# A change to a kernel

A Trainium2 kernel in Tile. Each change is traced through the code before it is run; then its result is given, and at the end why.

## The inputs

From the reference program:

~~~python
D_MODEL = 1024
BATCH = 1
SEQ = 1024
DEPTH = 1
MEM_LEN = 256
FOX_HEADS = 8
FOX_HEAD_DIM = 64
DSA_HEADS = 8
DSA_HEAD_DIM = 64
IDX_HEADS = 8
IDX_DIM = 64
MEM_HEADS = 4
MEM_HEAD_DIM = 128
BRANCH_WIDTH = 512
N_BRANCHES = 3
D_FF = 2816
ROPE_THETA = 10000.0
Q_BLOCK = 128
TOPK_MAX = 256
EPS = 1e-6
SPLIT_SIZES = (
    BRANCH_WIDTH, BRANCH_WIDTH, BRANCH_WIDTH,
    FOX_HEADS,
    BRANCH_WIDTH, DSA_HEAD_DIM, DSA_HEAD_DIM,
    IDX_HEADS * IDX_DIM, IDX_DIM, IDX_HEADS,
    BRANCH_WIDTH,
    N_BRANCHES * D_MODEL,
)
SPLIT_POINTS = tuple(int(v) for v in np.cumsum(SPLIT_SIZES)[:-1])
D_IN = int(sum(SPLIT_SIZES))
kernel_name = "hybrid_fox_dsa_mem_macaron"
_drawn_inputs = setup_inputs
def setup_inputs(seed: int = 0) -> dict:
    key = jax.random.key(seed)
    ks = jax.random.split(key, 24)
    f32 = jnp.float32
    def w(k, shape, fan_in):
        return jax.random.normal(k, shape, f32) * fan_in ** -0.5
    def gain(k, shape):
        return 1.0 + 0.02 * jax.random.normal(k, shape, f32)
    L = DEPTH
    return {
        "x": jax.random.normal(ks[0], (BATCH, SEQ, D_MODEL), f32),
        "mem": jax.random.normal(ks[1], (BATCH, MEM_LEN, D_MODEL), f32),
        "positions": jnp.broadcast_to(jnp.arange(SEQ, dtype=jnp.int32), (BATCH, SEQ)),
        "ffn1_norm": gain(ks[2], (L, D_MODEL)),
        "ffn1_w_gate": w(ks[3], (L, D_MODEL, D_FF), D_MODEL),
        "ffn1_w_up": w(ks[4], (L, D_MODEL, D_FF), D_MODEL),
        "ffn1_w_down": w(ks[5], (L, D_FF, D_MODEL), D_FF),
        "mix_norm": gain(ks[6], (L, D_MODEL)),
        "mem_norm": gain(ks[7], (L, D_MODEL)),
        "w_in": w(ks[8], (L, D_MODEL, D_IN), D_MODEL),
        "b_forget": 3.0 + 0.5 * jax.random.normal(ks[9], (L, FOX_HEADS), f32),
        "fox_q_norm": gain(ks[10], (L, FOX_HEAD_DIM)),
        "fox_k_norm": gain(ks[11], (L, FOX_HEAD_DIM)),
        "dsa_q_norm": gain(ks[12], (L, DSA_HEAD_DIM)),
        "dsa_k_norm": gain(ks[13], (L, DSA_HEAD_DIM)),
        "mem_q_norm": gain(ks[14], (L, MEM_HEAD_DIM)),
        "mem_k_norm": gain(ks[15], (L, MEM_HEAD_DIM)),
        "w_mem_kv": w(ks[16], (L, D_MODEL, 2 * BRANCH_WIDTH), D_MODEL),
        "w_branch": w(ks[17], (L, N_BRANCHES, BRANCH_WIDTH, D_MODEL), BRANCH_WIDTH),
        "w_out": w(ks[18], (L, D_MODEL, D_MODEL), D_MODEL),
        "ffn2_norm": gain(ks[19], (L, D_MODEL)),
        "ffn2_w_gate": w(ks[20], (L, D_MODEL, D_FF), D_MODEL),
        "ffn2_w_up": w(ks[21], (L, D_MODEL, D_FF), D_MODEL),
        "ffn2_w_down": w(ks[22], (L, D_FF, D_MODEL), D_FF),
    }
def setup_inputs(seed=0):
    import zlib
    import numpy as np
    out = dict(_drawn_inputs(seed))
    spreads = {}
    factors = {'ffn1_norm': 5.7,
     'mix_norm': 6.339,
     'mem_norm': 8.0,
     'fox_q_norm': 8.0,
     'fox_k_norm': 8.0,
     'dsa_q_norm': 8.0,
     'dsa_k_norm': 8.0,
     'mem_q_norm': 8.0,
     'mem_k_norm': 8.0,
     'ffn2_norm': 7.286}
    for name, (base, spread) in spreads.items():
        noise = np.random.default_rng([zlib.crc32(name.encode()), seed]).standard_normal(out[name].shape)
        drawn = base * np.exp(spread * noise) if base else spread * noise
        out[name] = __import__('jax').numpy.asarray(drawn.astype(out[name].dtype))
    for name, factor in factors.items():
        out[name] = (out[name] * factor).astype(out[name].dtype)
    return out
~~~

## The kernel

This version passes the check below. Parts that the changes do not touch are left out, as marked.

~~~python
import math
import numpy as np
import concourse.bass as bass
import concourse.tile as tile
from concourse import mybir
from concourse.masks import make_causal_mask, make_identity
F32 = mybir.dt.float32
F32R = mybir.dt.float32r
BF16 = mybir.dt.bfloat16
I32 = mybir.dt.int32
AF = mybir.ActivationFunctionType
OP = mybir.AluOpType
# ... lines 13 to 16 left out
S = 1024
# ... lines 18 to 22 left out
MEM = 256
EPS = 1e-6
BIG = 1e30
TAKEN = -3e38
C_FQ, C_FK, C_FV, C_FF = 0, 512, 1024, 1536
C_DQ, C_DK, C_IQ, C_IK, C_MQ, C_G = 1544, 2056, 2184, 2696, 2768, 3280
class _Engine:
    def __init__(self, flow, eng, name):
        self._f, self._e, self._n = flow, eng, name
    def __getattr__(self, op):
        fn = getattr(self._e, op)
        def call(*a, **k):
            out = k.get("out", a[0] if a else None)
            n = 1
            for d in out.shape[1:]:
                n *= d
            self._f.charge(self._n, self._cost(op, n, a, k))
            return fn(*a, **k)
        return call
    def _cost(self, op, n, a, k):
        if self._n == "PE":
            dt = a[2].dtype
            if op == "transpose":
                return 0.00085 * n
# ... lines 47 to 52 stand in the diff
            return 0.06 + 0.0022 * n
        if "accum_out" in k:
            return 0.15 + 0.0012 * n
        if op == "reciprocal":
            return 0.07 + 0.0064 * n
        if op in ("tensor_copy", "tensor_scalar", "tensor_scalar_mul", "tensor_scalar_add", "memset"):
            return 0.06 + 0.00055 * n
        return 0.06 + 0.00105 * n
class _Chain:
    def __init__(self, gen, deps=(), start=0.0):
        self.gen, self.deps, self.t, self.done, self.gate, self.n = gen, list(deps), start, False, None, 0
# ... lines 64 to 74 stand in the diff
        start = max(self.clk[eng], self.t + wait)
        self.clk[eng] = self.t = start + cost
        self.last = eng
    def sync(self):
        self.t = self.clk["PE"]
    def arrival(self):
        self.dma = max(self.dma, self.clk["PE"]) + 1.5
        return self.dma + 4.0
    def _step(self, c):
        self.t, self.last = max(c.t, *(d.t for d in c.deps)) if c.deps else c.t, None
        try:
            c.gate = None
            r = next(c.gen)
            c.n += 1
            if callable(r):
                c.gate, r = r, None
            c.t = self.t + self.margin if r is None else r
        except StopIteration:
            c.t, c.done = self.t, True
    def run(self, chains, width=3, filler=None, background=None, slack=0.0, pace=None, margin=0.0):
        self.margin = margin
        chains = list(chains)
        now = self.clk["PE"]
        for c in chains:
            c.t = max(c.t, now)
        while chains:
            chains = [c for c in chains if not c.done]
            if not chains:
                break
            if (background is not None and not background.done and background.t <= self.clk["PE"]
                    and self.clk["DVE"] <= self.clk["PE"] + self.LAG):
                self._step(background)
                continue
            ready = [c for c in chains[:width] if all(d.done for d in c.deps) and (c.gate is None or c.gate())]
            when = lambda c: max([c.t] + [d.t for d in c.deps])
            pick = next((c for c in ready if when(c) <= self.clk["PE"] + slack), None)
            if pick is None and filler is not None and not filler.done and (pace is None or pace()):
                filler.t = max(filler.t, 0.0)
                if filler.t <= self.clk["PE"] + slack:
                    pick = filler
            if pick is None:
                others = [c for c in (filler, background) if c is not None and not c.done]
                if ready:
                    pick = min(ready, key=when)
                elif others:
                    pick = min(others, key=when)
                else:
                    raise RuntimeError("chains wait for one another")
            self._step(pick)
        self.sync()
PACE, RESERVE = 4, 6
def trunk_layer_kernel(
    tc, x, mem, positions, ffn1_norm, ffn1_w_gate, ffn1_w_up, ffn1_w_down, mix_norm, mem_norm,
    w_in, b_forget, fox_q_norm, fox_k_norm, dsa_q_norm, dsa_k_norm, mem_q_norm, mem_k_norm,
    w_mem_kv, w_branch, w_out, ffn2_norm, ffn2_w_gate, ffn2_w_up, ffn2_w_down, out, dbg=None,
    phases=None,
# ... lines 131 to 137 stand in the diff
    def plain(ap):
        return ap.bitcast(F32) if ap.dtype == F32R else ap
    def load(o, i):
        nc.sync.dma_start(plain(o), plain(i))
    def store(o, i):
        nc.sync.dma_start(plain(o), plain(i))
    class Pool:
        def __init__(self, name, bufs, **kw):
            self._p = tc.alloc_tile_pool(name=name, bufs=bufs, reuse_waits="tile", **kw)
            self._sbuf = kw.get("space") is None
        def tile(self, shape, dtype, **kw):
            n = 1
            for d in shape[1:]:
                n *= d
            if self._sbuf and n * mybir.dt.size(dtype) >= 512:
                kw["align_bytes"] = 512
            return self._p.tile(shape, dtype, **kw)
        def release(self):
            self._p.release()
    def pool(name, bufs=1, **kw):
        return Pool(name, bufs, **kw)
    dram = tc.alloc_tile_pool(name="dram", bufs=1, space=DRAM)
    const = pool("const")
# ... lines 161 to 181 left out
    def split(high, low, v):
        A.copy(high, v)
# ... lines 184 to 186 left out
        more.update(pool=pool("wx"), wS=0, wH=0, wL=0)
    def slot(shape, dtype, tag):
        own = 2 if tag == "wS" else 3
        p = wp
        if more["pool"]:
            if more[tag] % 4 >= own:
                p = more["pool"]
            more[tag] += 1
        return p.tile(shape, dtype, tag=tag, name=tag, bufs=own if p is wp else 4 - own)
    def weights(src, shape, pool_=None, tag="w", bufs=4, factor=None):
        keep = fl.t, fl.last
        st = slot(shape, F32, "wS")
        for d, s in src if isinstance(src, list) else [(st, src)]:
            load(st[d] if isinstance(src, list) else d, s)
        if pool_ is None:
            wh, wl = slot(shape, F32R, "wH"), slot(shape, F32R, "wL")
        else:
            wh = pool_.tile(shape, F32R, tag=tag + "H", name="wH", bufs=bufs)
            wl = pool_.tile(shape, F32R, tag=tag + "L", name="wL", bufs=bufs)
        if factor is not None:
            V.tensor_mul(st, st, factor)
        split(wh, wl, st)
        fl.t, fl.last = keep
# ... lines 210 to 227 stand in the diff
        load(t, g[0].partition_broadcast(P))
        return t
    def normalise(tp, outs, rows, gain, tag="njunk", bufs=1):
        n = len(rows)
        v = tp.tile([P, n], F32, tag="nv", name="nv", bufs=3)
        for i, (out, row) in enumerate(zip(outs, rows)):
            junk = tp.tile([P, D], BF16, tag=tag, name="njunk", bufs=bufs) if out is row else out
            A.activation(junk, row, AF.Square, accum_out=v[:, i:i + 1])
        y = rsqrt_mean(tp, v, D)
        for i, (out, row) in enumerate(zip(outs, rows)):
            V.scalar_tensor_tensor(out, row, y[:, i:i + 1], gain, op0=OP.mult, op1=OP.mult)
    class Rows:
        def __init__(self, rp):
            self.rp = rp
            self.t = [rp.tile([P, 2, NK, 512], F32R, tag=f"u{c}", name=f"u{c}", bufs=1) for c in range(2)]
        def at(self, w, k, t0, n):
            return self.t[t0 // 512][:, w, k, t0 % 512:t0 % 512 + n]
        def half(self, w, i, t):
            return self.t[t // 4][:, w, 4 * i:4 * i + 4, t % 4 * P:(t % 4 + 1) * P]
        def again(self, c):
            t = self.rp.tile([P, 4, 2, S], F32R, tag=f"u{c}", name="o", bufs=1)
            return iter([(t[:, k, 0], t[:, k, 1]) for k in range(4)])
    def norm_rows(tp, row, gain, u, t, free=None, sq=None, **junk):
# ... lines 251 to 253 left out
        for c in range(2):
            pt = free("nT") if free else bank("nT")
            for k in range(4):
                T.transpose(pt[:, k * P:(k + 1) * P], sq[:, (4 * c + k) * P:(4 * c + k + 1) * P], ident)
# ... lines 258 to 261 left out
    def mm3(pt, terms, first, last, onto=False):
        n = len(terms)
        for i, (a, b) in enumerate(terms):
            T.matmul(pt, a, b, start=first and i == 0, stop=last and i == n - 1, skip_group_check=onto)
    class Block:
        def __init__(self, bp, srcs, ncols, bufs=5, tag="b", out=None):
            self.bp, self.srcs, self.ncols, self.bufs, self.tag, self.out = bp, srcs, ncols, bufs, tag, out
            self.ws, self.ready = [None] * len(srcs), [0.0] * len(srcs)
        def fetch(self, n=None):
            kper = 1024 // self.ncols
            for j in range(len(self.srcs) if n is None else min(n, len(self.srcs))):
                if self.ws[j] is None:
                    self.ws[j] = weights(self.srcs[j], [P, kper, self.ncols], self.bp, self.tag, self.bufs)
                    self.ready[j] = fl.arrival()
        def step(self, u, t, consume, after=None, last=True):
            self.fetch()
            if fl.clk["PE"] < self.ready[0]:
                yield self.ready[0]
            if after is not None:
# ... lines 281 to 283 left out
            for k in range(NK):
# ... lines 285 to 288 left out
                if after is not None and last and k % kper == kper - 1:
                    after.fetch(self.bufs - len(self.srcs) + k // kper + 1)
            yield from consume(t, pt)
# ... lines 292 to 309 left out
    class Combos:
# ... lines 311 to 332 left out
        def turned(self, row, get=bank):
            bs = []
            for c in range(2):
                pt = get("nT")
                for k in range(4):
                    T.transpose(pt[:, k * P:(k + 1) * P], row[:, (4 * c + k) * P:(4 * c + k + 1) * P], ident)
                bs.append(pt.rearrange("p (k t) -> p k t", k=4))
            return bs
        def parts(self, i, sl, v):
            hi, lo = self.high[i][:, :, sl], self.low[i][:, :, sl]
            A.copy(hi, v)
            V.tensor_sub(lo, v, hi.bitcast(F32))
        def first(self, t, row):
            sl = slice(t * P, (t + 1) * P)
            for i, b in zip((B11, B21), self.turned(row)):
                A.copy(self.raw[i][:, :, sl], b)
        def first_parts(self, t, row, get):
# ... lines 350 to 353 left out
            def rest():
                for i, b in bs:
                    A.copy(self.raw[i][:, :, sl], b)
            return rest
        def second(self, t, row):
            b12, b22 = self.turned(row)
            raw = {i: x[:, :, t * P:(t + 1) * P] for i, x in self.raw.items()}
            A.copy(raw[T1], b12)
            V.tensor_sub(raw[T3], b22, raw[T1])
            A.copy(raw[B22], b22)
# ... lines 364 to 373 left out
        def split(self, i, parts=1, only=None):
# ... lines 375 to 379 left out
            for k in range(0, 4, n) if only is None else only:
                A.copy(hi[:, k:k + n], raw[:, k:k + n])
                V.tensor_sub(lo[:, k:k + n], raw[:, k:k + n], hi[:, k:k + n].bitcast(F32))
        def left(self, shape, dtype):
            return self.lp.tile(shape, dtype, tag=f"t{T2}", name="left", bufs=1)
# ... lines 385 to 389 left out
    class FeedForward:
# ... lines 391 to 394 left out
        def split2(self, v, n=2, pool_=None):
            sh = [P, 2, 512]
            hi, lo = [pool_.tile(sh, F32R, tag=t, name=t, bufs=2) if pool_ else slot(sh, F32R, t) for t in ("wH", "wL")]
            A.copy(hi[:, :n], v)
# ... lines 399 to 446 left out
        def job(self, j, early=False):
# ... lines 448 to 460 left out
            def done(i, src=None):
                src = u[:, i] if src is None else src
                if gate:
                    A.activation(u[:, i], src, AF.Silu)
                else:
                    V.tensor_mul(u[:, i], src, g[:, i])
            A.copy(c11, x)
# ... lines 468 to 473 left out
            A.copy(c12, x)
            done(0)
            yield
            self.product(x, j, 7, False)
            A.copy(c22, y)
# ... lines 479 to 484 left out
            done(3)
            yield
            done(1)
            done(2, x)
# ... lines 489 to 567 left out
        def hid(self, dst, c, i, j):
            f, n = self.CHUNKS[c]
            load(dst, hid_s[j * HF + f:j * HF + f + n, :, i * 512:(i + 1) * 512].rearrange("f p t -> p f t"))
        def rows(self, dst, c, j, l):
            f, n = self.CHUNKS[c]
            r0 = (j * HF + f) * P
            load(dst, self.wd[r0:r0 + n * P, l * 512:(l + 1) * 512].rearrange("(f p) d -> p f d", p=P))
# ... lines 575 to 655 left out
        def second_half(self, half_done, tail):
# ... lines 657 to 676 left out
            def evacuate(n_):
                i, l = goes[n_]
                for t in range(4):
                    hv = self.h[4 * i + t][:, l * 512:(l + 1) * 512]
                    V.scalar_tensor_tensor(hv, acc[n_][0][t], 0.5, hv, op0=OP.mult, op1=OP.add)
# ... lines 682 to 705 left out
    def scratch(name, shape):
        return dram.tile(shape, F32, name=name)
# ... lines 708 to 726 left out
    def head_norm(tp, pt, nh, sq=None):
        hd = 512 // nh
        if sq is None:
            sq = tp.tile([P, 512], F32, tag="hx", name="hsq", bufs=4)
        A.activation(sq, pt, AF.Square)
# ... lines 732 to 734 left out
        V.tensor_tensor(
            sq.rearrange("p (h d) -> p h d", h=nh), pt.rearrange("p (h d) -> p h d", h=nh),
            y.unsqueeze(2).to_broadcast([P, nh, hd]), op=OP.mult,
        )
        return sq
    def turn(tp, xn, scale=None):
        pt = bank("turn")
        for j in range(4):
            T.transpose(pt[:, j * P:(j + 1) * P], xn[:, j * P:(j + 1) * P], ident)
# ... lines 744 to 746 left out
        if scale is None:
            split(thf, tlf, pt)
        else:
            A.activation(thf, pt, AF.Identity, scale=scale)
            V.scalar_tensor_tensor(tlf, pt, scale, thf.bitcast(F32), op0=OP.mult, op1=OP.subtract)
        return th, tl
    def store_pairs(dst, t, parts):
        for i, th in enumerate(parts):
            store(dst[i].rearrange("(a b) d t -> (b d) a t", b=2)[:, :, t * P:(t + 1) * P], th)
    def mem_kv(ff):
# ... lines 757 to 766 left out
        yield from until(2)
# ... lines 768 to 771 left out
        yield from until(5)
        v = ff.tp.tile([P, 2], F32, name="mv")
        for t in range(2):
            A.activation(mh.rearrange("p k m -> p (k m)")[:, :D], rows[t], AF.Square, accum_out=v[:, t:t + 1])
# ... lines 776 to 778 left out
        for t in range(2):
            yield from until((6, 0)[t])
            for c in range(2):
                pt = bank("nT")
                g = rows[t][:, c * 512:(c + 1) * 512]
                for k in range(4):
                    T.transpose(pt[:, k * P:(k + 1) * P], g[:, k * P:(k + 1) * P], ident)
                ks, ms = slice(4 * c, 4 * c + 4), slice(t * P, (t + 1) * P)
                g = g.rearrange("p (k t) -> p k t", k=4)
                V.tensor_tensor(g, pt.rearrange("p (k t) -> p k t", k=4), gm[:, ks].unsqueeze(2).to_broadcast([P, 4, P]),
                                op=OP.mult)
                split(mh[:, ks, ms], ml[:, ks, ms], g)
        for i in range(2):
            acc = None
            for kk in range(2):
                yield from until(2)
                e = stage()
                load(e, w_mem_kv[kk * 512:(kk + 1) * 512, i * 512:(i + 1) * 512].rearrange("(k p) f -> p k f", p=P))
                for half in range(2):
                    yield from until((4, 6)[half])
                    wh, wl = ff.split2(e[:, 2 * half:2 * half + 2])
                    yield from until((5, 0)[half])
                    if acc is None:
                        acc = [bank("kv") for t in range(2)]
# ... lines 803 to 807 left out
            yield from until(2)
            e = stage()
            s = lambda n: e[:, n].bitcast(F32R)
            for t in range(2):
                ms = slice(t * P, (t + 1) * P)
                if i == 0:
# ... lines 814 to 816 left out
                    for j in range(4):
                        T.transpose(pt[:, j * P:(j + 1) * P], xn[:, j * P:(j + 1) * P], ident)
# ... lines 819 to 827 left out
    def rope_tables(tmp, pi, cs, sn, ang, k, r):
# ... lines 829 to 834 left out
        V.tensor_tensor(
            ang, pf.unsqueeze(2).to_broadcast([P, NT, 32]), inv.unsqueeze(1).to_broadcast([P, NT, 32]), op=OP.mult
# ... lines 837 to 841 left out
        for dst, shift in ((sn, 0.0), (cs, 0.25)):
            yield
            V.tensor_scalar(k, ang, 1.0 / (2 * math.pi), shift, op0=OP.mult, op1=OP.add)
            V.tensor_scalar(k, k, magic, magic, op0=OP.add, op1=OP.subtract)
            V.scalar_tensor_tensor(r, k, -c1, ang, op0=OP.mult, op1=OP.add)
            V.scalar_tensor_tensor(r, k, -c2, r, op0=OP.mult, op1=OP.add)
            V.scalar_tensor_tensor(r, k, -c3, r, op0=OP.mult, op1=OP.add)
# ... lines 849 to 851 left out
            A.activation(dst, r, AF.Sin)
    def gained_tables(cs, sn, gr, cg, sg):
        for a in range(2):
            ga = gr[:, a * 32:(a + 1) * 32].unsqueeze(1).to_broadcast([P, NT, 32])
            gb = gr[:, (1 - a) * 32:(2 - a) * 32].unsqueeze(1).to_broadcast([P, NT, 32])
            V.tensor_tensor(cg[:, :, a], cs, ga, op=OP.mult)
            V.tensor_tensor(sg[:, :, a], sn, gb, op=OP.mult)
        V.tensor_scalar_mul(sg[:, :, 0], sg[:, :, 0], -1.0)
    def rotate(tp, o, xv, cv, sv0, sv1, n, op1=OP.add):
        t2 = tp.tile([P, n, 2, 32], F32, tag="hx", name="rot2", bufs=4)
        V.tensor_tensor(o, xv, cv, op=OP.mult)
        V.tensor_tensor(t2[:, :, 0], xv[:, :, 1], sv0, op=OP.mult)
        V.tensor_tensor(t2[:, :, 1], xv[:, :, 0], sv1, op=OP.mult)
        if op1 == OP.add:
# ... lines 866 to 869 left out
    def log_sigmoid(z, parts):
        a, e, s2, q = parts
        V.scalar_tensor_tensor(a, z, -1.0, z, op0=OP.mult, op1=OP.max)
        A.activation(e, a, AF.Exp, scale=-1.0)
# ... lines 874 to 878 left out
        for d in (15, 13, 11, 9, 7, 5, 3):
            V.scalar_tensor_tensor(q, q, 1.0 / d, s2, op0=OP.add, op1=OP.mult)
        V.scalar_tensor_tensor(q, q, 1.0, a, op0=OP.add, op1=OP.mult)
        V.tensor_scalar_min(e, z, 0.0)
        V.scalar_tensor_tensor(q, q, -2.0, e, op0=OP.mult, op1=OP.add)
        return q
    class Gates:
        def __init__(self, u):
            self.u, self.got, self.tp = u, {}, None
        def fetch(self, d):
            if d < 24 and d not in self.got:
                c0 = C_G + d * P
                self.got[d] = weights(w_in[:, c0:c0 + P].rearrange("(k p) f -> p k f", p=P), [P, NK, P])
        def work(self):
            self.fetch(0)
            self.fetch(1)
            for d0 in range(0, 24, 2):
                for c, d in ((0, d0), (0, d0 + 1), (1, d0), (1, d0 + 1)):
                    if c:
                        self.fetch(d + 2)
                    wh, wl = self.got[d]
# ... lines 900 to 908 left out
                    A.activation(sg, pt, AF.Tanh, scale=0.5)
                    store(g_s[d][:, sl], sg)
                    yield keep
    def select(sp, t):
# ... lines 913 to 918 left out
        k, nf = [sp.tile([P, 1], I32, tag=nm, name=nm, bufs=3) for nm in ("sk", "sn")]
        cnt = sp.tile([P, 1], F32, tag="scnt", name="scnt", bufs=3)
        thr = 511.0 - n
        A.activation(junk, wk, AF.Sign, accum_out=cnt)
        V.tensor_scalar(k, cnt, thr, -1.0, op0=OP.is_ge, op1=OP.mult)
        V.tensor_scalar(nf, k, 0x3FFFFFFF, None, op0=OP.bitwise_xor)
        for b in range(30, -1, -1):
            yield
            A.activation(junk, wk, AF.Sign, bias=nf.bitcast(F32)[:, 0:1], accum_out=cnt)
            V.tensor_scalar(k, cnt, thr, float(1 << b), op0=OP.is_lt, op1=OP.mult)
# ... lines 929 to 933 left out
        V.tensor_scalar(y, wk, lo[:, 0:1], 0.0, op0=OP.is_gt, op1=OP.add, accum_out=c2[:, 0:1])
        yield
        V.tensor_scalar(y, wk, lo[:, 0:1], 3e38, op0=OP.is_le, op1=OP.mult)
        V.tensor_tensor_reduce(out=q, in0=y, in1=wk, scale=1.0, scalar=3e38, op0=OP.add, op1=OP.min,
                               accum_out=c2[:, 1:2])
        yield
        V.tensor_scalar(c2[:, 0:1], c2[:, 0:1], 255.5, None, op0=OP.is_gt)
        V.copy_predicated(lo, c2[:, 0:1].bitcast(I32), c2[:, 1:2])
        V.tensor_scalar(y, wk, lo[:, 0:1], 0.0, op0=OP.is_gt, op1=OP.add, accum_out=c2[:, 2:3])
        V.tensor_scalar(c2[:, 3:4], c2[:, 2:3], -1.0, 256.0, op0=OP.mult, op1=OP.add)
        yield
        V.tensor_scalar(q, wk, lo[:, 0:1], None, op0=OP.is_equal)
        yield
        one = sp.tile([P, 1], F32, tag="one", name="one", bufs=1)
        V.memset(one, 1.0)
        V.tensor_tensor_scan(wk, one.to_broadcast([P, n]), q, 0.0, OP.mult, OP.add)
        yield
        V.scalar_tensor_tensor(q, wk, c2[:, 3:4], q, op0=OP.is_le, op1=OP.mult)
        V.tensor_tensor(y, y, q, op=OP.add)
        mk = sp.tile([P, S], BF16, tag="mk", name="mk", bufs=1)[:, :n]
        V.tensor_scalar(mk, y, 1.0, BIG, op0=OP.subtract, op1=OP.mult)
        store(mask_s[t][:, :n], mk)
        yield
    def store_sums(tp, sums, dst):
        V.reciprocal(sums, sums)
        yield
        rt = bank("rT")
        T.transpose(rt[0:8, 0:P], sums, ident)
        rs = tp.tile([8, P], F32, tag="rs", name="rs", bufs=2)
        V.tensor_copy(rs, rt[0:8, 0:P])
        store(dst, rs)
    def head64(tp, operands, bias, tri, dst, rdst, tags=None):
        qs, kh, kl, v, there = operands()
        sums = tp.tile([P, NT], F32, tag="sums", name="sums", bufs=3)
        fl.t = max(fl.clk["PE"], there)
        yield
        def scores(ch):
            prs = []
            for t in (2 * ch, 2 * ch + 1):
                n = (t + 1) * P
                q = qs[:, t * P:(t + 1) * P]
                tag, bufs = ("ns", 4) if tags is None or ch % 2 == 0 else (tags[t % 2], 2)
                ns = tp.tile([P, S], F32, tag=tag, name="ns", bufs=bufs)[:, :n]
                nmx = tp.tile([P, 2], F32, tag="nmx", name="nmx", bufs=4)
                parts = []
                for c0 in range(0, n, 512):
                    c1 = min(n, c0 + 512)
                    diag = tri and c1 == n
                    sp = bank("sp")[:, :c1 - c0]
                    mm3(sp, [(q, kh[:, c0:c1]), (q, kl[:, c0:c1])], True, not diag)
                    if diag:
                        T.matmul(sp[:, -P:], identb, trib, start=False, stop=True)
                    parts.append((c0, c1, sp))
                keep = fl.t
                best = 3e38
                for i, (c0, c1, sp) in enumerate(parts):
                    V.tensor_tensor_reduce(
                        out=ns[:, c0:c1], in0=sp, in1=bias(t)[:, c0:c1], scale=-0.125, scalar=best,
                        op0=OP.add, op1=OP.min, accum_out=nmx[:, i:i + 1],
                    )
                    best = nmx[:, i:i + 1]
                A.activation(ns, ns, AF.Exp, bias=best, scale=-1.0, accum_out=sums[:, t:t + 1])
                prs.append((ns, fl.t))
                if t % 2 == 0:
                    fl.t = keep
            return prs
        po, prs = None, scores(0)
        for ch in range(4):
            if tags is not None and ch < 3:
                fl.t = max(prs[0][1] - 2.5, fl.clk["PE"] - 1.0)
                yield
                ahead = scores(ch + 1)
            fl.t = prs[1][1]
            yield
            if po is None:
                po = bank("po")
            o0 = (ch % 2) * 256
            def pv(i, w, ph, pl):
                last = i == ch
                for j, pp in enumerate((ph, pl)):
                    T.matmul(po[:, o0:o0 + 256], v[:, 2 * i], pp[:, 0:256], start=i == 0 and j == 0, stop=False)
                    q0 = P if last else 0
                    T.matmul(po[:, o0 + q0:o0 + 256], v[:, 2 * i + 1], pp[:, 256:w],
                             start=False, stop=last and j == 1)
            wait = []
            for i in range(ch + 1):
                w = 384 if i == ch else 512
                pt = bank("pT")
                p0, p1 = prs[0][0], prs[1][0]
                T.transpose(pt[:, 0:P], p0[:, 2 * i * P:(2 * i + 1) * P], ident)
                T.transpose(pt[:, P:2 * P], p1[:, 2 * i * P:(2 * i + 1) * P], ident)
                if i < ch:
                    T.transpose(pt[:, 2 * P:3 * P], p0[:, (2 * i + 1) * P:(2 * i + 2) * P], ident)
                T.transpose(pt[:, w - P:w], p1[:, (2 * i + 1) * P:(2 * i + 2) * P], ident)
                keep = fl.t
                ph = tp.tile([P, 512], F32R, tag="ph", name="ph", bufs=3)
                pl = tp.tile([P, 512], F32R, tag="pl", name="pl", bufs=3)
                split(ph[:, :w], pl[:, :w], pt[:, :w])
                wait.append((fl.t, i, w, ph, pl))
                if len(wait) > 1:
                    fl.t = wait[0][0]
                    pv(*wait.pop(0)[1:])
                fl.t = max(keep, wait[0][0])
                yield
            pv(*wait.pop(0)[1:])
            if ch % 2:
                lo = tp.tile([P, 512], F32, tag="lo", name="lo", bufs=1)
                os = tp.tile([P, 512], F32, tag="os", name="os", bufs=2)
                A.copy(lo[0:64], po[64:128])
                V.tensor_add(os[0:64], po[0:64], lo[0:64])
                store(dst[:, (ch // 2) * 512:(ch // 2 + 1) * 512], os[0:64])
                po = None
            if ch < 3:
                prs = ahead if tags is not None else scores(ch + 1)
        yield from store_sums(tp, sums, rdst)
    def load_q(tp, src, h, tag="qs"):
        t = tp.tile([P, S], F32R, tag=tag, name="qs", bufs=2)
        for i in range(2):
            load(t[i * 64:(i + 1) * 64], src[i, h])
        return t
    def load_k(tp, parts):
        ks = []
        for i in range(2):
            t = tp.tile([P, S], F32R, tag=f"ks{i}", name=f"ks{i}", bufs=2)
            for b in range(2):
                load(t[b * 64:(b + 1) * 64], parts[i])
            ks.append(t)
        return ks
    def load_v(tp, src):
        t = tp.tile([P, NT, P], F32R, tag="vs", name="vs", bufs=2)
        load(t, src)
        return t
    def fox_head(tp, h):
        cb = tp.tile([P, S], F32, tag="cb", name="cb", bufs=2)
        def operands():
            r = (load_q(tp, fq_s, h), *load_k(tp, (fk_s[0, h], fk_s[1, h])), load_v(tp, fv_s[h]))
            load(cb, c_s[h].partition_broadcast(P))
            return (*r, fl.clk["PE"] + 4.0)
        yield from head64(tp, operands, lambda t: cb, True, o_s[0, h // 2][(h % 2) * 64:(h % 2 + 1) * 64], r_s[0, h])
    def sparse_head(tp, kv, masks, h, got):
        def operands():
            for i in (h, h + 1):
                if i < 8 and i not in got:
                    got[i] = load_q(tp, dq_s, i, ("qs", "qs", "cb")[i % 3]), fl.clk["PE"] + 4.0
            return (got[h][0], *kv, got[h][1])
        yield from head64(tp, operands, lambda t: masks[t], False,
                          o_s[1, h // 2][(h % 2) * 64:(h % 2 + 1) * 64], r_s[1, h],
                          (("ks0", "ks1"), ("vs", "cb"))[h % 2])
    def mem_operands(new, h):
        qh, ql, km = new("qs", [P, S]), new("vs", [P, S]), new("ks0", [P, 2, MEM])
        load(qh, mq_s[0, h])
        load(km, km_s[h])
        load(ql, mq_s[1, h])
        return qh, ql, km
    def mem_head(tp, h, ahead):
        scale = 128.0 ** -0.5
        new = lambda tag, shape: tp.tile(shape, F32R, tag=tag, name=tag, bufs=2)
        qh, ql, km = ahead["operands"] if h == 0 else mem_operands(new, h)
        vm = new("ks1", [P, 2, 2, P])
        load(vm, vm_s[h])
        sums = tp.tile([P, NT], F32, tag="sums", name="sums", bufs=3)
        fl.t = max(fl.t, fl.clk["PE"]) + (4.0 if h else 0.0)
        yield
        for cp in range(2):
            po = None
            for ch in (2 * cp, 2 * cp + 1):
                prs = []
                sp = bank("spm")
                for t in (2 * ch, 2 * ch + 1):
                    sl = slice(t * P, (t + 1) * P)
                    mm3(sp[:, (t % 2) * MEM:(t % 2 + 1) * MEM],
                        [(qh[:, sl], km[:, 0]), (qh[:, sl], km[:, 1]), (ql[:, sl], km[:, 0])], True, True)
                ns = tp.tile([P, S], F32, tag="ns", name="ns", bufs=4)
                nmx = tp.tile([P, 2], F32, tag="nmx", name="nmx", bufs=4)
                V.reduce_max(nmx, sp.rearrange("p (a m) -> p a m", a=2), axis=AX.X)
                V.tensor_scalar_mul(nmx, nmx, -scale)
                for i in range(2):
                    A.activation(ns[:, i * MEM:(i + 1) * MEM], sp[:, i * MEM:(i + 1) * MEM], AF.Exp,
                                 bias=nmx[:, i:i + 1], scale=scale, accum_out=sums[:, 2 * ch + i:2 * ch + i + 1])
                yield
                pt = bank("pT")
                for kb in range(2):
                    for i in range(2):
                        T.transpose(pt[:, (2 * kb + i) * P:(2 * kb + i + 1) * P],
# ... lines 1118 to 1122 left out
                if po is None:
                    po = bank("po")
                o0 = (ch - 2 * cp) * 256
# ... lines 1126 to 1130 left out
            A.copy(os, po)
            store(o_s[2, h][:, cp * 512:(cp + 1) * 512], os)
        if h == 0:
            ahead["pool"].release()
        yield from store_sums(tp, sums, r_s[2, h])
    def branch(tp, n, os_, first, dst):
        got = {}
        def fetch(dp):
            if dp < 4 and dp not in got:
                got[dp] = weights(w_branch[n][:, dp * 256:(dp + 1) * 256].rearrange("(k p) f -> p k f", p=P), [P, 4, 256])
# ... lines 1141 to 1143 left out
        for dp in range(4):
            fetch(dp + 2)
            wh, wl = got.pop(dp)
# ... lines 1147 to 1154 left out
            if dst is not None and dp == 0:
# ... lines 1156 to 1159 left out
            for c, d in tiles:
# ... lines 1161 to 1173 left out
                V.scalar_tensor_tensor(g, g, 1.0, pt, op0=OP.add, op1=OP.mult)
                if not first:
                    V.tensor_add(g, g, m)
                if dst is None:
                    store(mg_s[d][:, sl], g)
                else:
                    hv, lv = [dst["u2"].at(w, d, c * 512, 512) for w in range(2)]
                    A.activation(hv, g, AF.Identity, scale=0.5)
                    V.scalar_tensor_tensor(lv, g, 0.5, hv.bitcast(F32), op0=OP.mult, op1=OP.subtract)
# ... lines 1183 to 1195 left out
        fl.t, fl.last = keep
# ... lines 1197 to 1217 left out
    nm = lambda *ts: normalise(nmp, [rows[t] for t in ts], [rows[t] for t in ts], gain)
# ... lines 1219 to 1244 left out
    for dst, src in ((gfx, fox_q_norm), (gfk, fox_k_norm)):
        for b in range(2):
            load(dst[b * 64:(b + 1) * 64], src[0].unsqueeze(1))
# ... lines 1248 to 1256 left out
    pos_i = vec.tile([P, NT], I32, name="pos_i")
# ... lines 1258 to 1278 left out
    def to_mix(t, free=None):
        m = mixing
        stage = (lambda: slot([P, D], F32, "wS")) if free else (
            lambda: wx.tile([P, D], F32, tag="wS", name="wS", bufs=2))
        return norm_rows(m["np"], ff.h[t], m["gain"], m["u"], t, free, stage)
    def beside(i, y):
        m = mixing
        if i == 5:
# ... lines 1287 to 1291 left out
            def free(name):
                m["y"] += 1
                return y[m["y"] % 4]
            m["norms"] = [to_mix(t, free) for t in range(4)]
# ... lines 1296 to 1315 left out
    gates.tp = sgp
# ... lines 1317 to 1326 left out
    tp = pool("proj")
# ... lines 1328 to 1335 left out
    def prepare():
        ab = [sel.tile([P, 4, 256], F32, tag="work", name="ab", bufs=3) for _ in range(2)]
        for i in range(2):
            A.copy(ab[i].rearrange("p t c -> p (t c)"), nps[i])
# ... lines 1340 to 1342 left out
        for i in range(2):
            ts = slice(4 * i, 4 * i + 4)
            split(vB[:, ts, 0:64], vB[:, ts, 64:128], ab[i][:, :, 64:128])
            V.tensor_scalar_mul(iw[:, ts], ab[i][:, :, 192:200], 8.0 ** -0.5 * 64.0 ** -0.5)
            V.tensor_tensor(z[:, ts], ab[i][:, :, 248:256], bf.unsqueeze(1).to_broadcast([P, 4, 8]), op=OP.add)
# ... lines 1348 to 1351 left out
        yield from rope_tables(tmp, pos_i, cs, sn, a2[:, 0], a2[:, 1], r2)
# ... lines 1353 to 1360 left out
        for i in range(2):
            ts = slice(4 * i, 4 * i + 4)
            rotate(tp, kk[:, ts, 0].rearrange("p t (a d) -> p t a d", a=2),
                   ab[i][:, :, 128:192].rearrange("p t (a d) -> p t a d", a=2),
                   csb[:, ts], sn[:, ts], sn[:, ts], 4, OP.subtract)
            A.activation(sq3[:, ts], ab[i][:, :, 0:64], AF.Square)
        yield
        v = tp.tile([P, NT], F32, tag="hv", name="hv", bufs=3)
        V.reduce_sum(v, sq3, axis=AX.X)
        y = rsqrt_mean(tp, v, 64)
        yield
        for i in range(2):
            ts = slice(4 * i, 4 * i + 4)
            V.tensor_tensor(sq3[:, ts], ab[i][:, :, 0:64], y[:, ts].unsqueeze(2).to_broadcast([P, 4, 64]), op=OP.mult)
# ... lines 1375 to 1392 left out
        for t in range(NT):
            T.transpose(lt[0:8, t * P:(t + 1) * P], lf[:, t], ident)
# ... lines 1395 to 1398 left out
        A.copy(lrow, lt[0:8])
        V.tensor_tensor_scan(crow, one[0:8].to_broadcast([8, S]), lrow, 0.0, OP.mult, OP.add)
# ... lines 1401 to 1405 left out
    def index_queries(t, pt):
        o = tp.tile([P, 512], F32, tag="hx", name="hxn", bufs=4)
        cb = cs[:, t].unsqueeze(1).unsqueeze(1).to_broadcast([P, 8, 2, 32])
        sb = sn[:, t].unsqueeze(1).to_broadcast([P, 8, 32])
        rotate(tp, o.rearrange("p (h a d) -> p h a d", h=8, a=2), pt.rearrange("p (h a d) -> p h a d", h=8, a=2),
               cb, sb, sb, 8, OP.subtract)
# ... lines 1412 to 1422 left out
        for h_ in range(8):
            fl.t = max(start, fl.clk["PE"])
# ... lines 1425 to 1428 left out
            A.activation(pt2[:, :n], pt2[:, :n], AF.Relu)
# ... lines 1430 to 1432 left out
            else:
                V.scalar_tensor_tensor(acc[:, :n], pt2[:, :n], iw[:, t, h_:h_ + 1], acc[:, :n], op0=OP.mult, op1=OP.add)
            yield ready
        V.tensor_tensor(acc[:, n - P:n], acc[:, n - P:n], trib, op=OP.add)
        store(sc_s[t][:, :n], acc[:, :n])
        sel_ready.append(t)
    def selection():
        active, nxt = [], 2
        while active or nxt < NT:
            while len(active) < 2 and nxt < NT and nxt in sel_ready:
                active.append(chain(select(sel, nxt), start=fl.clk["PE"]))
                nxt += 1
            if not active:
                yield fl.clk["PE"] + 5.0
# ... lines 1447 to 1449 left out
            active = [c for c in active if not c.done]
            yield min([c.t for c in active], default=fl.clk["PE"])
    index_queries.first, index_queries.deps = 2, [prep]
    sel_c = chain(selection())
    def normed(dst, nh, scale):
        def consume(t, pt):
# ... lines 1456 to 1458 left out
            if nh == 8:
                store_pairs(dst, t, parts)
            else:
                for i, w in enumerate(parts):
                    store(dst[i].rearrange("h d t -> d h t")[:, :, t * P:(t + 1) * P], w)
# ... lines 1464 to 1482 left out
    ahead = {}
    def first_operands():
        p = ahead["pool"] = tc.alloc_tile_pool(name="ahead", bufs=1, reuse_waits="tile", side="right")
        v = p.tile([P, 2 * S + 2 * MEM], F32R, name="first")
        parts = {"qs": v[:, :S], "vs": v[:, S:2 * S], "ks0": v[:, 2 * S:].rearrange("p (i m) -> p i m", i=2)}
        ahead["operands"] = mem_operands(lambda tag, shape: parts[tag], 0)
# ... lines 1489 to 1497 left out
    tp = pool("att")
    masks, shared_pool = [], {}
    right = {}
    def finish(c):
        keep, keep_clk = (fl.t, fl.last), dict(fl.clk)
        while not c.done:
            fl._step(c)
        (fl.t, fl.last), fl.clk = keep, keep_clk
    def fill():
# ... lines 1507 to 1519 left out
        yield from first
        os_ = []
        places = u.again(1)
        for k in range(4):
            while not foxes[2 * k + 1].done:
                yield fl.clk["PE"] + 1.0
            os_.append(o_loaded(op, 0, k, places))
            yield fl.clk["PE"] + 2.0
        right["places"] = u.again(0)
        right["last"] = branch(op, 1, b_os, False, right)
        for i, t in enumerate(branch(op, 0, os_, False, None)):
            if i == 13:
                next(right["last"])
            if len(b_os) < 4 and sparses[2 * len(b_os) + 1].done:
                b_os.append(o_loaded(op, 1, len(b_os), right["places"]))
            yield t
    shared, b_os, q_got = [], [], {}
    def sparse_operands():
        mp = shared_pool["masks"] = pool("masks")
        for t in range(NT):
            masks.append(mp.tile([P, (t + 1) * P], BF16, name=f"mask{t}"))
            if t < 2:
                if t:
                    V.memset(masks[t][:, :P], 0.0)
                V.tensor_copy(masks[t][:, t * P:], trib)
            else:
                load(masks[t], mask_s[t][:, :(t + 1) * P])
        shared.extend((*load_k(tp, (dk_s[0], dk_s[1])), load_v(tp, vB_s)))
    def sparse_chain(i):
        if i == 0:
            finish(sel_c)
            sparse_operands()
        else:
            yield lambda: len(shared) > 0
        yield from sparse_head(tp, shared, masks, i, q_got)
    mems = [chain(mem_head(tp, i, ahead)) for i in range(4)]
    foxes = [chain(fox_head(tp, i)) for i in range(8)]
    sparses = [chain(sparse_chain(i)) for i in range(8)]
    fill_c = chain(fill())
    heads = mems + foxes + sparses
    left = 2 * 24 * 2 - gates_f.n + 40
    total = 4 * 10 + 8 * 16 + 8 * 20
    def pace():
        return fill_c.n <= min(left * (sum(c.n for c in heads) / total) + PACE, left - RESERVE)
    fl.run(heads, width=2, filler=fill_c, background=sel_c, pace=pace)
    op = right["op"]
    shared_pool["masks"].release()
    tp.release()
    open_more()
    wx = more["pool"]
    up2 = pool("u2")
    u2 = right["u2"] = Rows(up2)
    outs = [Block(None, col_srcs(w_out, i * 512, 512), 512, 4) for i in range(2)]
    def last_branch():
        while len(b_os) < 4:
            b_os.append(o_loaded(op, 1, len(b_os), right["places"]))
        yield fl.clk["PE"] + 8.0
        yield lambda: fill_c.done
        for i, t in enumerate(right["last"]):
            if i in (8, 13, 17):
                outs[0].fetch((i - 4) // 4)
            yield t
    fl.run([chain(last_branch())], filler=fill_c)
    while not fill_c.done:
# ... lines 1584 to 1594 left out
    tp = pool("norm3", side="right")
# ... lines 1596 to 1628 left out
    fl.run(block_chains(blocks, u2, NT, after=Next()), width=4)
# ... lines 1630 to 1645 left out
    def rows_out(ts):
        for t in ts:
# ... lines 1648 to 1664 left out
def kernel(**inputs):
    import concourse.bacc as bacc
    from concourse.bass_utils import run_bass_kernel_spmd
    nc = bacc.Bacc("TRN2", target_bir_lowering=False, num_devices=1, dynamic_dma_scratch_size=1024)
    arrays, args = {}, []
    for name in _INS:
        a = np.ascontiguousarray(inputs[name])
        arrays["in_" + name] = a
        args.append(nc.dram_tensor("in_" + name, a.shape, mybir.dt.from_np(a.dtype), kind="ExternalInput").ap())
    args.append(nc.dram_tensor("out_0", (1, S, D), F32, kind="ExternalOutput").ap())
# ... lines 1675 to 1678 left out
~~~

## The check

Each version is built for the chip and then run in the instruction-level simulator with its race detector on. The run must end, and the outputs must be finite and agree with the reference within bounds. A version can fail by a data race, a semaphore race, a deadlock, NaN or inf, wrong values, a read of memory that it has not written, or a refusal by the build. The simulator fills memory that was never written with NaN and refuses most reads of bytes that still belong to an earlier tile. Tile gives a tile its slot at its first write; tiles of one tag take their slots in the order in which the code first writes them, while other ready work may be reordered; a deadlock over slots is found when the kernel is built.

## Change 1, to the kernel above

~~~diff
--- before.py
+++ after.py
@@ -47,6 +47,8 @@
             if dt == F32R:
                 return 0.000417 * n * (1 if n >= 256 else 4)
             return 0.000417 * n
+        if self._n == "POOL":
+            return 0.2 + 0.002 * n
         if self._n == "ACT":
             return 0.06 + 0.00088 * n
         if op == "tensor_tensor_scan":
@@ -64,11 +66,12 @@
 class _Flow:
     LAT, SAME, LAG = 0.2, 0.13, 1.0
     def __init__(self, nc):
-        self.clk = {"PE": 0.0, "ACT": 0.0, "DVE": 0.0}
+        self.clk = {"PE": 0.0, "ACT": 0.0, "DVE": 0.0, "POOL": 0.0}
         self.t = self.dma = self.margin = 0.0
         self.T = _Engine(self, nc.tensor, "PE")
         self.A = _Engine(self, nc.scalar, "ACT")
         self.V = _Engine(self, nc.vector, "DVE")
+        self.G = _Engine(self, nc.gpsimd, "POOL")
         self.last = None
     def charge(self, eng, cost):
         wait = self.LAT if self.last != eng else 0.0 if eng == "PE" else self.SAME
@@ -131,7 +134,7 @@
 ):
     nc = tc.nc
     fl = _Flow(nc)
-    T, A, V = fl.T, fl.A, fl.V
+    T, A, V, G = fl.T, fl.A, fl.V, fl.G
     chain = _Chain
     x, mem, out = x[0], mem[0], out[0]
     w_in, w_mem_kv, w_branch, w_out = w_in[0], w_mem_kv[0], w_branch[0], w_out[0]
@@ -210,18 +213,18 @@
         return wh, wl
     def rsqrt_mean(tp, v, n):
         shape = list(v.shape)
-        V.tensor_scalar(v, v, 1.0 / n, EPS, op0=OP.mult, op1=OP.add)
+        G.tensor_scalar(v, v, 1.0 / n, EPS, op0=OP.mult, op1=OP.add)
         y = tp.tile(shape, F32, tag="rs_y", name="rs_y", bufs=3)
         a = tp.tile(shape, F32, tag="rs_a", name="rs_a", bufs=3)
-        V.tensor_scalar(y.bitcast(I32), v.bitcast(I32), -0.5, 1597466476.0, op0=OP.mult, op1=OP.add)
+        G.tensor_scalar(y.bitcast(I32), v.bitcast(I32), -0.5, 1597466476.0, op0=OP.mult, op1=OP.add)
         k0, k1, k2 = 1.8760914, -1.2510822, 0.37499164
-        V.scalar_tensor_tensor(a, y, k2 ** 0.5, y, op0=OP.mult, op1=OP.mult)
-        V.tensor_mul(a, a, v)
-        V.scalar_tensor_tensor(a, a, k1 / k2 ** 0.5, a, op0=OP.add, op1=OP.mult)
-        V.scalar_tensor_tensor(y, a, k0, y, op0=OP.add, op1=OP.mult)
-        V.tensor_mul(a, y, y)
-        V.scalar_tensor_tensor(a, a, -0.5, v, op0=OP.mult, op1=OP.mult)
-        V.scalar_tensor_tensor(y, a, 1.5, y, op0=OP.add, op1=OP.mult)
+        G.scalar_tensor_tensor(a, y, k2 ** 0.5, y, op0=OP.mult, op1=OP.mult)
+        G.tensor_mul(a, a, v)
+        G.scalar_tensor_tensor(a, a, k1 / k2 ** 0.5, a, op0=OP.add, op1=OP.mult)
+        G.scalar_tensor_tensor(y, a, k0, y, op0=OP.add, op1=OP.mult)
+        G.tensor_mul(a, y, y)
+        G.scalar_tensor_tensor(a, a, -0.5, v, op0=OP.mult, op1=OP.mult)
+        G.scalar_tensor_tensor(y, a, 1.5, y, op0=OP.add, op1=OP.mult)
         return y
     def gain_row(tp, g):
         t = tp.tile([P, D], F32, tag="gain_row", name="gain_row", bufs=1)
~~~

### Trace

1. Hunks, in order.
   - `_cost`: a branch `if self._n == "POOL"` returns `0.2 + 0.002 * n`. It touches Python timing only.
   - `_Flow.__init__`: `self.clk` gains the key `"POOL"`, and `self.G = _Engine(self, nc.gpsimd, "POOL")` is added.
   - Kernel head: `T, A, V, G = fl.T, fl.A, fl.V, fl.G`.
   - `rsqrt_mean`: nine calls move from `V` to `G`. They are two `tensor_scalar` (one on int32 views), five `scalar_tensor_tensor` and two `tensor_mul`. Tiles touched are `v` (the caller's), `rs_y` and `rs_a`, with bufs=3 each. Shapes, tags and constants are unchanged, and no PSUM bank is named.

2. Does the wrapper handle the new engine? `out = k.get("out", a[0] if a else None)` takes `a[0]`. Each of the nine calls passes its destination first, so `out.shape[1:]` is (2,), (8,) or similar. `_cost` skips the "PE" branch and returns at the POOL branch. `charge` then indexes `self.clk["POOL"]`, which the second hunk creates. `finish` saves `dict(fl.clk)` and restores it, so the key survives. `G` is bound in the kernel function before `rsqrt_mean` runs. Whether a left-out line uses a module name `G` is not visible; the printed code uses only `C_G` and lower-case `g`. Nothing is missing here in the printed lines.

3. Can any operand lie in PSUM? The Trainium skill, page "PSUM — Partial Sum Buffer", says GpSimd has no PSUM access and that the build refuses such an operand.
   - `y` and `a` come from `tp.tile(...)`, where `tp` is a pool made by `pool(...)`. The printed pools passed here ("proj", "norm3" and the like) have no `space`, so they are SBUF.
   - `normalise`: `v = tp.tile([P, n], F32, tag="nv", ...)`, SBUF.
   - `mem_kv`: `v = ff.tp.tile([P, 2], F32, name="mv")`, an SBUF working pool.
   - `prepare`: `v = tp.tile([P, NT], F32, tag="hv", ...)`, SBUF.
   - `head_norm`: its call is in left-out lines 732 to 734. The `pt` there is PSUM but is read by `A.activation(sq, pt, AF.Square)` and by `V.tensor_tensor`. In `prepare` the same "hv" tag with bufs=3 is the reduction's result in the same pool; for `head_norm` itself the line is unseen.
   On the printed lines every GpSimd operand is SBUF.

4. Are the instructions legal on GpSimd? `tensor_scalar` takes two immediates and one SBUF tensor. `tensor_mul` takes two SBUF tensors, which is the ordinary two-input case in the skill's GPSIMD page. `scalar_tensor_tensor` uses an immediate scalar (`k2 ** 0.5`, `k0`, 1.5) and two SBUF inputs. The Trainium skill does not say whether that form exists on GpSimd; it mentions it only for the Vector engine's cross-quadrant check. All operands start at partition 0 and are 4-byte aligned. This stays the one open question of legality, and no printed line refuses it.

5. Do the numbers survive? The seed is `G.tensor_scalar(y.bitcast(I32), v.bitcast(I32), -0.5, 1597466476.0, ...)`. For v = 1.0 the bits are 1065353216. Halved and negated that is -532676608, and the sum is 1064789868. In fp32 the spacing at this size is 64, so the seed is off by at most some tens of ulp in y.
   The GPSIMD page says the ordinary elementwise path computes in fp32, while a `tensor_tensor` add with both inputs and the output all one 32-bit integer dtype goes native. This is `tensor_scalar`, with a fractional immediate, so fp32 holds and the integer result is about the same whichever way it rounds. For v = 1.0, y is about 0.966. Then a = 0.612·0.934 ≈ 0.571, (a − 2.043)·a ≈ −0.840, and y = (−0.840 + 1.876)·0.966 ≈ 1.001. The Newton step gives about 1.000. The polynomial and Newton steps absorb a seed error of 1e-5 relative. No NaN arises, because `EPS` keeps v positive.

6. Are reads and writes across engines ordered? In `normalise`, ACT writes `v[:, i:i + 1]` by `accum_out`, GpSimd rewrites `v` and writes `y`, and DVE reads `y[:, i:i + 1]` as a pointer scalar. These are tracked tile accesses, and no critical section or hand-made semaphore surrounds them, so Tile emits the waits. `y.bitcast(I32)` is a view of the same tile, so the following F32 read depends on it.

7. Does the GPSIMD page's warning apply? It says consecutive Pool instructions are no barrier between Q7 cores when one reads partitions that another core wrote. Here every operation is elementwise on the same rows: core k reads partitions 16k to 16k+15 that core k wrote in the previous instruction. No cross-core read appears within `rsqrt_mean`. The next reader is DVE, and Tile makes it wait.

8. Port contention: with two SBUF inputs on DVE and a GpSimd read, the second to issue blocks until the first finishes. That costs time but neither side waits for a later instruction, so it cannot cycle. The loads and stores printed use `nc.sync`, so they need no GpSimd descriptors.

9. Can slots now lock? Per call, `rs_y` is first written by the seed on POOL and last read on DVE, and `rs_a` lives wholly on POOL.
   - Trips 1 to 3 of a tag take slots 0, 1, 2. Trip 4 takes a slot that an earlier trip has given up after its last reader.
   - In `normalise` no yield lies between `rsqrt_mean` and the use of `y`. `head_norm` is a plain function that returns `sq`, so it also completes its use before another chain steps.
   - `prepare` is different: `y = rsqrt_mean(tp, v, 64)`, then `yield`, then the read of `y[:, ts]`. If other `rs_y` allocations in that pool are emitted during the yield, prepare's slot is still held and they have only the other two.

10. Does the new cost widen that yield? On DVE, `prepare`'s nine calls cost roughly 9·(0.13 + 0.07), about 1.8 µs. On POOL it is 9·(0.13 + 0.216), about 3.1 µs. So `c.t` moves about 1.3 µs later. A row step of a 512-column block is around 24 matmuls of 512 columns, 24·0.213, about 5 µs of modelled PE time. At most about one additional `head_norm` fits in the added delay, against two free slots. The list of chains at that point is left out, so this is not fully closed, but the added count stays at about one on the printed costs.

11. Other schedule effects: emission order may shift elsewhere, since `fl.t` drives `_step`. `run` raises only when nothing is ready, and readiness depends on `deps` and gates, not on clock values. The attention phase's printed heads contain no `rsqrt_mean`. `keep`/`fl.t` handling in `weights` is untouched.

12. Weighing: no printed line gives a wrong value, a race or an unwritten read. Remaining risks are a build refusal of `scalar_tensor_tensor` on GpSimd, then a slot deadlock from the shifted emission order around `prepare`. The riskiest new access is GpSimd's use of `v`; the printed SBUF allocation `v = tp.tile([P, n], F32, tag="nv", name="nv", bufs=3)` closes it for `normalise`, as its counterparts do in `mem_kv` and `prepare`. The forecast is that the version passes.

Verdict before the run: it passes the check (chance of passing: 66 in 100).

### Result

The version was refused by the build.

~~~text
ValueError: I-161: Engine Pool is invalid for TensorScalarPtr instruction. Must be DVE. A scalar_tensor_tensor runs only on the Vector engine (DVE), and the compiler refuses the program. Use nc.vector.scalar_tensor_tensor
  line 1221, in <lambda>: nm = lambda *ts: normalise(nmp, [rows[t] for t in ts], [rows[t] for t in ts], gain)
  line 239, in normalise: y = rsqrt_mean(tp, v, D)
  line 221, in rsqrt_mean: G.scalar_tensor_tensor(a, y, k2 ** 0.5, y, op0=OP.mult, op1=OP.mult)
  line 40, in call: return fn(*a, **k)
~~~

## Why change 1 failed

Another version passed the same check. Against the failing version (the hunks that bear on the fault; 7 others are left out):

~~~diff
--- before.py
+++ after.py
@@ -213,18 +213,22 @@
         return wh, wl
     def rsqrt_mean(tp, v, n):
         shape = list(v.shape)
-        G.tensor_scalar(v, v, 1.0 / n, EPS, op0=OP.mult, op1=OP.add)
         y = tp.tile(shape, F32, tag="rs_y", name="rs_y", bufs=3)
-        a = tp.tile(shape, F32, tag="rs_a", name="rs_a", bufs=3)
-        G.tensor_scalar(y.bitcast(I32), v.bitcast(I32), -0.5, 1597466476.0, op0=OP.mult, op1=OP.add)
-        k0, k1, k2 = 1.8760914, -1.2510822, 0.37499164
-        G.scalar_tensor_tensor(a, y, k2 ** 0.5, y, op0=OP.mult, op1=OP.mult)
-        G.tensor_mul(a, a, v)
-        G.scalar_tensor_tensor(a, a, k1 / k2 ** 0.5, a, op0=OP.add, op1=OP.mult)
-        G.scalar_tensor_tensor(y, a, k0, y, op0=OP.add, op1=OP.mult)
-        G.tensor_mul(a, y, y)
-        G.scalar_tensor_tensor(a, a, -0.5, v, op0=OP.mult, op1=OP.mult)
-        G.scalar_tensor_tensor(y, a, 1.5, y, op0=OP.add, op1=OP.mult)
+        a = tp.tile(shape, F32, tag="rs_a", name="rs_a", bufs=1)
+        b = tp.tile(shape, F32, tag="rs_b", name="rs_b", bufs=1)
+        ts, tt = G.tensor_scalar, G.tensor_tensor
+        V.tensor_scalar(v, v, 1.0 / n, EPS, op0=OP.mult, op1=OP.add)
+        V.tensor_scalar(y.bitcast(I32), v.bitcast(I32), -0.5, 1597466476.0, op0=OP.mult, op1=OP.add)
+        tt(a, y, y, op=OP.mult)
+        tt(a, a, v, op=OP.mult)
+        ts(b, a, 0.37499164, -1.2510822, op0=OP.mult, op1=OP.add)
+        tt(b, b, a, op=OP.mult)
+        ts(b, b, 1.8760914, 0.0, op0=OP.add, op1=OP.add)
+        tt(y, b, y, op=OP.mult)
+        tt(a, y, y, op=OP.mult)
+        tt(a, a, v, op=OP.mult)
+        ts(a, a, -0.5, 1.5, op0=OP.mult, op1=OP.add)
+        tt(y, a, y, op=OP.mult)
         return y
     def gain_row(tp, g):
         t = tp.tile([P, D], F32, tag="gain_row", name="gain_row", bufs=1)
~~~

The message decides the case: a `scalar_tensor_tensor` runs only on the Vector engine, and the build refuses one on Pool.

Change 1 moved five such calls in `rsqrt_mean` from `V` to `G`, and `G` wraps `nc.gpsimd`. The traceback runs from `normalise` through `rsqrt_mean` to the wrapper's `return fn(*a, **k)`. The two `G.tensor_scalar` calls stand earlier in `rsqrt_mean` and were not refused. The first call of the forbidden form, `G.scalar_tensor_tensor(a, y, k2 ** 0.5, y, op0=OP.mult, op1=OP.mult)`, is. The message names the instruction TensorScalarPtr, although the scalar here is a Python float, so an immediate does not exempt the call. The other four calls have the same form and would be refused likewise (not run).

In the kernel before the change the same calls stood as `V.scalar_tensor_tensor`, and the engine alone protected them.

The repair's printed hunk rewrites the polynomial and the Newton step with `ts, tt = G.tensor_scalar, G.tensor_tensor`, and puts the two opening `tensor_scalar` calls back on `V`. No `scalar_tensor_tensor` remains on Pool in `rsqrt_mean`. That cures the fault, since the forbidden instruction is gone.

On a chip. The build refuses this version, so no program exists and nothing reaches a chip.

The trace in hindsight. Step 4 met the deciding lines and let them through. It wrote "The Trainium skill does not say whether that form exists on GpSimd", then ended with "no printed line refuses it", so the lack of a printed refusal counted as permission. The printed code offered a warning: every printed `scalar_tensor_tensor` in the kernel before the change is on `V`, and no printed line before the diff puts one on Pool. The Vector page also lists `scalar_tensor_tensor` among Vector instructions. Together they should have lowered the 66.

Step 12 did rank this refusal as the first remaining risk. Step 5's conclusion is sound and its figures are off by rounding: y is about 0.9664, its square is about 0.934, 0.612·0.934 is about 0.572 rather than 0.571, and the polynomial then gives about 1.000 rather than 1.001.

The slot deadlock raised in steps 9 and 10 was not met before the refusal. The passing version keeps three `rs_y` slots and was built.

To carry over. When a change moves calls to the GpSimd engine, check each instruction form separately for legality there: `scalar_tensor_tensor` is Vector-only according to the message, even with immediate scalars and SBUF operands.
